# A change to a kernel

A Trainium2 kernel in raw Bass. Each change is traced through the code before it is run; then its result is given, and at the end why.

## The inputs

From the reference program:

~~~python
D_MODEL = 1024
BATCH = 1
SEQ = 512
DEPTH = 1
GRID_W = 64
CTX_LEN = 256
D_MIX = D_MODEL
GLA_WIDTH = D_MIX // 2
POOL_WIDTH = D_MIX - GLA_WIDTH
GLA_HEADS = 4
GLA_DV = GLA_WIDTH // GLA_HEADS
GLA_DK = GLA_DV // 2
GLA_QK = GLA_HEADS * GLA_DK
GATE_RANK = 16
GATE_NORMALIZER = 16.0
GLA_CHUNK = 64
POOL_GROUPS = 4
POOL_GC = POOL_WIDTH // POOL_GROUPS
POOL_WINDOWS = (2, 4, 8, 16)
N_EXPERTS = 32
TOP_K = 4
D_FF = D_MODEL
SWIGLU_LIMIT = 7.0
SWIGLU_ALPHA = 1.702
EXPERT_BLOCK = 128
N_MOD = 6
EPS = 1e-6
D_IN = 2 * GLA_QK + 2 * GLA_WIDTH + 2 * GATE_RANK + POOL_WIDTH
SPLIT_POINTS = (GLA_QK, 2 * GLA_QK, 2 * GLA_QK + GLA_WIDTH, 2 * GLA_QK + 2 * GLA_WIDTH,
                2 * GLA_QK + 2 * GLA_WIDTH + GATE_RANK, 2 * GLA_QK + 2 * GLA_WIDTH + 2 * GATE_RANK)
DEPTH_2 = 2
PLE_DIM = 256
ROPE_THETA = 10000.0
NORM_EPS = 1e-6
Q_BLOCK = 128
RET_WIDTH = D_MODEL // 2
RET_HEADS = 8
RET_HEAD_DIM = RET_WIDTH // RET_HEADS
RET_CHUNK = 128
S5_GROUP = 16
S5_STATE = 64
def setup_inputs(seed=0):
    out = dict(first_inputs(seed))
    for name, value in second_inputs(seed + 1).items():
        if name != "x":
            out[name + "_2"] = value
    return out
def setup_inputs(seed=0):
    import zlib
    import numpy as np
    out = dict(_drawn_inputs(seed))
    spreads = {}
    factors = {'gla_norm_w': 4.098, 'b_gu': 5.493, 'b_down': 6.488, 'diff_lambda_q1_2': 6.033}
    for name, (base, spread) in spreads.items():
        noise = np.random.default_rng([zlib.crc32(name.encode()), seed]).standard_normal(out[name].shape)
        drawn = base * np.exp(spread * noise) if base else spread * noise
        out[name] = __import__('jax').numpy.asarray(drawn.astype(out[name].dtype))
    for name, factor in factors.items():
        out[name] = (out[name] * factor).astype(out[name].dtype)
    return out
~~~

## The kernel

This version passes the check below. Parts that the changes do not touch are left out, as marked.

~~~python
import numpy as np
import concourse.bass as bass
from concourse import mybir
F32 = mybir.dt.float32
F32R = mybir.dt.float32r
BF16 = mybir.dt.bfloat16
I32 = mybir.dt.int32
U32 = mybir.dt.uint32
ALU = mybir.AluOpType
ACT = mybir.ActivationFunctionType
AX = mybir.AxisListType
EPS = 1e-6
# ... lines 13 to 105 left out
        self.u, self.limit, self.squares, self.loop = 0, None, 2, None
    def wait_ge(self, sem, value):
        if value > self.seen.get(sem, 0):
            self.seen[sem] = value
            if self.loop is None:
                self.e.wait_ge(sem, value)
            else:
                j, per, after = self.loop
                self.e.wait_ge(sem, j * per.get(sem, 0) + value)
                self.e.sem_inc(after, 1)
# ... lines 116 to 128 left out
    def free(self, name):
        if not self.at.known:
            self.frees.setdefault(name, []).append((self.sem, self.n))
# ... lines 132 to 143 left out
class Vector(Side):
    def tt(self, o, x, y, op, key=None):
        self.own()
        self.inc(self.e.tensor_tensor(o, x, y, op), key)
# ... lines 148 to 153 left out
    def stt(self, o, x, s, y, op0, op1, key=None):
        self.own()
        self.inc(self.e.scalar_tensor_tensor(out=o, in0=x, scalar=s, in1=y, op0=op0, op1=op1), key)
    def copy(self, o, x, key=None):
        self.own()
        self.inc(self.e.tensor_copy(o, x), key)
# ... lines 160 to 171 left out
class Scalar(Side):
    def act(self, o, x, f, key=None, bias=None, scale=None, accum=None):
        kw = {}
        if bias is not None:
            kw["bias"] = bias
        if scale is not None:
            kw["scale"] = scale
        if accum is not None:
            kw["accum_out"] = accum
        self.own()
        self.inc(self.e.activation(o, x, f, **kw), key)
    def copy(self, o, x, key=None):
        self.act(o, x, ACT.Copy, key)
class Tensor(Side):
# ... lines 186 to 193 left out
    def bank(self, name, held=(), at=None):
        b = at
        while b is None:
            b = self.turn % 8
            self.turn += 1
            if b in held or b in self.inuse:
                b = None
        self.banks[name] = b
        self.prev[name] = self.cur.get(b)
        self.cur[b] = name
        return b
    def claim(self, name):
        for sem, value in self.frees.get(self.prev[name], ()):
            self.wait_ge(sem, value)
    def mm(self, o, l_, r_, start, stop, key=None, count=False):
        ins = self.e.matmul(o, l_, r_, start=start, stop=stop, skip_group_check=True)
        if count or key is not None:
# ... lines 211 to 216 left out
    def tp(self, o, x, key=None, count=False):
        k = x.shape[0]
        ins = self.e.transpose(o, x, self.ident[0:k, 0:k])
        if count or key is not None:
            self.inc(ins, key)
# ... lines 222 to 227 left out
        self.before = slot[3]
# ... lines 229 to 252 left out
def build(nc, ins, out):
    TOFF, _ = table_offsets()
    I = ins
# ... lines 256 to 270 left out
    PB = [PS[:, i * 512:(i + 1) * 512] for i in range(8)]
# ... lines 272 to 289 left out
    def pe(*key):
        return s_pe, at_pe[key]
    def dve(*key):
        return s_dve, at_dve[key]
    def act(*key):
        return s_act, at_act[key]
    def pool(*key):
        return s_pool, at_pool[key]
    def loaded(name):
        return s_ld.get(name), n_ld.get(name, 0)
    def load(q, name, dst, src, first=True):
        if name not in s_ld:
            s_ld[name] = sem("s_ld_" + name)
        if not at_pe.known:
            n_ld[name] = n_ld.get(name, 0) + 16
        q.e.dma_start(dst, src).then_inc(s_ld[name], 16)
    def a(lo, n, shape=None):
        v = ar[:, lo:lo + n]
        return v if shape is None else v.rearrange("p (a b) -> p a b", b=shape)
    def r(lo, n, shape=None):
        v = arr[:, lo:lo + n]
        return v if shape is None else v.rearrange("p (a b) -> p a b", b=shape)
# ... lines 312 to 315 left out
    def hk(k):
        return H[:, k * 512:(k + 1) * 512]
    def bank_of(name):
        return PB[banks[name]] if name in banks else PB[0]
# ... lines 320 to 328 left out
    def fetch(s, st, i):
        w = st.pieces[i]
        if w.before is not None:
# ... lines 332 to 340 left out
    def conv_hi(q, st, i):
        if i < len(st.units) and (q.limit is None or i < q.limit):
# ... lines 343 to 347 left out
            q.inc(q.e.activation(h, raw, ACT.Copy), (st.tag, "hi", i))
    def conv_lo(q, st, i):
        if i < len(st.units) and (q.limit is None or i < q.limit):
# ... lines 351 to 354 left out
            q.inc(q.e.tensor_tensor(lo, raw, h.bitcast(F32), ALU.subtract), (st.tag, "lo", i))
# ... lines 356 to 427 left out
    X = main_stream("x", [x for x in OLD if x not in LENT])
    l_in, l_out = I["ret_s5_w_in_2"][0], I["ret_s5_w_out_2"][0]
    HCH = [512, 512, 256, 128]
    def plan_x(w, kt, lo, n):
        kp = SLOT // n
        for k in range(0, kt, kp):
            if len(X.pieces) == 30:
                for x in LENT:
                    x[3] = ("all", "lent back")
                X.slots = list(reversed(LENT)) + X.slots
            g = min(kp, kt - k)
            X.plan(lambda w=w, k=k, g=g, lo=lo, n=n: wsrc(w[k * 128:(k + g) * 128, :], lo, n), g, n)
    def plan_ffn(l):
        for f in range(2):
            lo = f * 1408
            for n in HCH:
                plan_x(I["ffn_w_gate_2"][l], 8, lo, n)
                plan_x(I["ffn_w_up_2"][l], 8, lo, n)
                lo += n
            for c in range(2):
# ... lines 448 to 456 stand in the diff
    for c in range(2):
        plan_x(l_out, 8, c * 512, 512)
    plan_ffn(0)
    plan_ple(0)
    for c in range(6):
        plan_x(I["diff_w_qkv_2"][0], 8, c * 512, 512)
    for c in range(2):
        plan_x(I["diff_w_o_2"][0], 8, c * 512, 512)
    plan_ffn(1)
    plan_ple(1)
    def dense_units(st, u0, n_units, conv, q, last, between):
        for i in range(n_units):
# ... lines 469 to 471 left out
            if between is not None:
                between(i)
# ... lines 474 to 478 left out
    def dense(q, conv, st, widths, kt, evac, mode="fm", ntile=4, between=None):
        for c, width in enumerate(widths):
            nt = (width // 128) if mode == "fm" else ntile
            n_u = units_of(width, kt)
            def last(c=c, nt=nt):
                for m in range(nt):
                    evac(c, m)
            dense_units(st, q.u, n_u, conv, q, last, between if c == 0 else None)
            q.u += n_u
    def dense_pe(p, st, name, widths, x_of, kt, mode="fm", ntile=4, n=512, after=None, between=None):
        for c, width in enumerate(widths):
# ... lines 490 to 493 left out
            while k0 < kt:
                u, h, l_ = take_unit(p, st)
                last = k0 + u.kt == kt
                for m in range(nt):
# ... lines 498 to 503 left out
                    for k in range(u.kt):
# ... lines 505 to 507 left out
                        if mode == "fm":
                            xh, xl, tok = x_of(kk)
                            if tok is not None:
# ... lines 511 to 514 left out
                        else:
                            xh, xl, tok = x_of(kk, m)
                            if tok is not None:
# ... lines 518 to 520 left out
                    if last and after is not None:
# ... lines 522 to 525 left out
                if between is not None and c == 0:
                    between(i)
# ... lines 528 to 549 left out
    for l in range(2):
        vec(f"mix{l}", r2(I["norm_mix_2"][l], 8), 8)
        vec(f"ffn{l}", r2(I["norm_ffn_2"][l], 8), 8)
        vec(f"ple{l}", r2(I["norm_ple_2"][l], 8), 8)
# ... lines 554 to 563 left out
    def load_sp(s):
        load(s, "kc", KC[:, :], I["tabs"][:, 0:256])
        load(s, "x", xt, I["x"][0].rearrange("(t p) d -> p t d", p=128))
        load(s, "ctx", ct, I["ctx"][0].rearrange("(t p) d -> p t d", p=128))
    def load_act(q):
        for name, at, n, half, src in R1:
            load(q, "rows", rows[at:at + n, half * 128:half * 128 + 128], src)
    def load_pe(p):
        p.wait_ge(*loaded("kc"))
        p.wait_ge(*loaded("x"))
        for k in range(8):
            b = p.bank(("xt", k))
            p.claim(("xt", k))
            for t in range(4):
                p.tp(PB[b][:, t * 128:(t + 1) * 128], xt[:, t, k * 128:(k + 1) * 128], ("xt", k) if t == 3 else None)
        p.wait_ge(*loaded("ctx"))
        for k in range(8):
            b = p.bank(("ct", k))
            p.claim(("ct", k))
            for t in range(2):
                p.tp(PB[b][:, t * 128:(t + 1) * 128], ct[:, t, k * 128:(k + 1) * 128], ("ct", k) if t == 1 else None)
        b = p.bank("cols")
        p.wait_ge(*loaded("rows"))
        p.claim("cols")
        p.tp(PB[b][:, 0:n0], rows[0:n0, 0:128])
        p.tp(PB[b][:, n0:n0 + 48], rows[0:48, 128:256], "cols")
    def load_dve(v):
        for k in range(8):
            v.wait_ge(*pe("xt", k))
            v.copy(hk(k), bank_of(("xt", k))[:, :])
# ... lines 594 to 615 left out
    def sumsq_pe(p, tag, nk, T, sq, mat=None, held=()):
        b = p.bank(("sumsq", tag), held)
        for k in range(nk):
# ... lines 619 to 621 left out
            p.mm(PB[b][:, 0:T], ones if mat is None else mat, sq[k % 2][:, 0:T], k == 0, k == nk - 1, ("sumsq", tag, k))
    def root1_dve(v, tag, nk, T, r_, scale):
        v.wait_ge(*pe("sumsq", tag, nk - 1))
        v.ts(r_, bank_of(("sumsq", tag))[:, 0:T], scale, EPS, ALU.mult, ALU.add, ("var", tag))
# ... lines 626 to 632 left out
    def ada_pe(p, c):
# ... lines 634 to 656 left out
        for j in range(4):
            p.tp(PB[b][:, 2 * j:2 * j + 2], mr[:, j * 128:(j + 1) * 128], ("adat", c) if j == 3 else None)
# ... lines 659 to 681 left out
    def mod_act(q):
# ... lines 683 to 685 left out
        sumsq_act(q, "x", hk, 8, 512, sq1)
# ... lines 687 to 692 left out
        for k in range(8):
            for s, dst in ((0, HNh[:, k, 0:512]), (1, HNh[:, k, 512:768])):
                q.wait_ge(*dve("hn scaled", s, k))
                q.act(dst, ntmp[s][:, 0:dst.shape[-1]], ACT.Identity, ("hn high", s, k), bias=M(0, k, s))
# ... lines 697 to 702 left out
    def mod_dve(v):
# ... lines 704 to 713 left out
        for k in range(8):
            for s in range(2):
                n, r_ = (512, rx) if s == 0 else (256, rc)
                src = hk(k) if s == 0 else HC[:, k, :]
                cols_ = slice(0, 512) if s == 0 else slice(512, 768)
                x = ntmp[s][:, 0:n]
                v.stt(x, src, gm[:, s, k:k + 1], r_, ALU.mult, ALU.mult, ("hn scaled", s, k))
                v.wait_ge(*act("hn high", s, k))
                v.stt(HNl[:, k, cols_], x, M(0, k, s), HNh[:, k, cols_].bitcast(F32), ALU.add, ALU.subtract,
# ... lines 723 to 740 left out
    def proj_pe(p):
        bs = [p.bank(("qk", m)) for m in range(6)]
        for u_ in range(4):
            u, h, l_ = take_unit(p, W)
            p.wait_ge(*W.lo(u.i))
            for m in range(4):
                ms = slice(m * 128, (m + 1) * 128)
                for k in range(2):
                    kk = 2 * u_ + k
                    p.wait_ge(*dve("hn", 0, kk))
# ... lines 751 to 754 left out
                if m >= 2:
                    for k in range(2):
                        kk = 2 * u_ + k
                        p.wait_ge(*dve("hn", 1, kk))
# ... lines 759 to 824 left out
    def pool_pe(p):
# ... lines 826 to 838 left out
        p.wait_ge(*loaded("wpool"))
# ... lines 840 to 861 left out
    def gates_pe(p):
        p.wait_ge(*loaded("wgk"))
# ... lines 864 to 869 left out
    def gates_dve(v):
# ... lines 871 to 880 left out
        v.wait_ge(*loaded("scan"))
# ... lines 882 to 897 left out
        q.act(f1, f1, ACT.Exp, scale=-1.0)
# ... lines 899 to 930 left out
        q.act(KM, QM, ACT.Exp, scale=-1.0 / 16)
        q.act(QM, QM, ACT.Exp, scale=1.0 / 16)
# ... lines 933 to 1037 left out
    def gla_dve(v):
        for ht in range(2):
            for d in range(2):
# ... lines 1041 to 1047 left out
                v.wait_ge(*loaded("mask"))
# ... lines 1049 to 1060 left out
                for i, n in enumerate(ORDER[d]):
# ... lines 1062 to 1066 left out
                    nxt = lastslot if i < 3 else ((i - 3) if d == 0 else 7 - (i - 3))
# ... lines 1068 to 1102 left out
    def square_act(q, tag, k):
        q.wait_ge(*dve("resid", tag, k))
        if k >= q.squares:
            q.wait_ge(*pe("ssq", tag, k - q.squares))
# ... lines 1107 to 1149 left out
    def resid(v, name, gcol=None, tag=None):
        def f(c, m):
            kk = c * 4 + m
            v.wait_ge(*pe(name, c, m))
            b = bank_of((name, c, m))[:, :]
            if gcol is None:
                v.tt(hk(kk), b, hk(kk), ALU.add, ("resid", tag, kk))
            else:
                v.stt(hk(kk), b, gcol(kk), hk(kk), ALU.mult, ALU.add, ("resid", tag, kk))
            v.free((name, c, m))
            if tag is not None:
                v.jobs.append(square_dve(v, tag, kk))
# ... lines 1162 to 1166 left out
    def none(c, m):
# ... lines 1168 to 1173 left out
    def split_dve(v, tag, hl, src, nk=8):
        for k in range(nk):
            v.wait_ge(*act("high", tag, k))
# ... lines 1177 to 1197 left out
    def biases_dve(v):
        yield
        yield
        v.wait_ge(*loaded("bias"))
# ... lines 1202 to 1267 left out
    def router_pe(p):
# ... lines 1269 to 1273 left out
        p.wait_ge(*loaded("router"))
# ... lines 1275 to 1321 left out
    def route_dve(v):
# ... lines 1323 to 1337 left out
        for name in ("tri", "iota", "tok", "pmod", "sel"):
            v.wait_ge(*loaded("t_" + name))
# ... lines 1340 to 1425 left out
    def halves_dve(v, z, name, hi, lo):
        v.wait_ge(*z.act("high", *name))
# ... lines 1428 to 1430 left out
        p.bank(name, at=0)
        p.claim(name)
        p.bank(name, at=1)
# ... lines 1434 to 1462 left out
    def gu_pe(p, z, e, i, what, lhs, after=None):
# ... lines 1464 to 1583 left out
    per, which = {}, [0]
# ... lines 1585 to 1632 left out
    def loop_dve(v):
        def body(x):
            x.copy(SELJ[0:96, :], SELX[0:96, bass.ds(x.loop[0] + 1, 1)].to_broadcast([96, 128]), "sel")
            for i in range(NUNIT):
                conv_lo(x, LW, i)
            xturn_dve(x, LOOP, "x", 0)
            for k in range(8):
                next_unit(x, conv_lo, LW)
            gate_dve(x, LOOP, "x")
            for k in range(8):
                next_unit(x, conv_lo, LW)
            up_dve(x, LOOP, "x")
            halves_dve(x, LOOP, ("at", "x"), ATh, ATl)
            for k in range(8):
                next_unit(x, conv_lo, LW)
        looped(v, "v", body)
    def loop_act(q):
        def body(x):
            for i in range(NUNIT):
                conv_hi(x, LW, i)
            xturn_act(x, LOOP, "x", 0)
            for k in range(8):
                next_unit(x, conv_hi, LW)
            gate_act(x, LOOP, "x")
            for k in range(8):
                next_unit(x, conv_hi, LW)
            halves_act(x, LOOP, ("at", "x"), ATh)
            for k in range(8):
                next_unit(x, conv_hi, LW)
# ... lines 1662 to 1672 left out
    def xw(lo, n, shape=None):
        v = place(ARENA + 10240 + lo, n)
        return v if shape is None else v.rearrange("p (a b) -> p a b", b=shape)
# ... lines 1676 to 1697 left out
    def combine_act(q):
        def gated(t):
            for k in range(8):
                if k % 4 == 0:
                    q.wait_ge(*pe("yt", t, k // 4))
                if t >= 2:
                    q.wait_ge(*dve("combined", t - 2))
                q.act(TM[t % 2][:, k, :], bank_of(("yt", t, k // 4))[:, (k % 4) * 128:(k % 4 + 1) * 128], ACT.Copy,
                      ("gated", t), scale=M(5, k))
                q.free(("yt", t, k // 4))
            q.wait_ge(*dve("combined", t))
            if t >= 2:
                q.wait_ge(*pe("ssq0", t - 2))
            q.act(SQC[t % 2], h_rows(t), ACT.Square, ("square0", t))
        for t in range(4):
# ... lines 1713 to 1715 left out
            q.act(YA[t % 2], RW[(t % 2) * 4], ACT.Copy, ("weighted", t), scale=WTS[:, 4 * t:4 * t + 1])
            if t:
                gated(t - 1)
        gated(3)
    def combine_dve(v):
# ... lines 1721 to 1723 left out
        def added(t):
            v.wait_ge(*act("gated", t))
            v.tt(h_rows(t), TM[t % 2], h_rows(t), ALU.add, ("combined", t))
        for t in range(4):
            ya = YA[t % 2]
            v.wait_ge(*act("weighted", t))
            for k in range(1, 4):
                i, x = 4 * t + k, (t % 2) * 4 + k
                v.wait_ge(s_rw[x], 16 * (t // 2 + 1))
                v.stt(ya, RW[x], WTS[:, i:i + 1], ya, ALU.mult, ALU.add, ("summed", t, k))
# ... lines 1734 to 1736 left out
    def combine_pe(p):
# ... lines 1738 to 1747 left out
        for t in range(4):
            for h in range(2):
# ... lines 1750 to 1753 left out
                for k in range(4):
                    kk = 4 * h + k
                    p.tp(PB[b][:, k * 128:(k + 1) * 128], YA[t % 2][:, kk * 128:(kk + 1) * 128],
# ... lines 1757 to 1761 left out
    HN2h, HN2l = r(0, 4096, 512), r(4096, 4096, 512)
    sq2 = [a(21504, 512), a(22016, 512)]
    ACC, dgn, RB = a(22528, 512), a(23040, 512, 128), a(23552, 512)
    scaled = a(23040, 512)
    rtn = SM[:, 80:88]
    def hn(tag):
        return lambda k: (HN2h[:, k, :], HN2l[:, k, :], dve("hn", tag, k))
    def hn_tm(tag):
        return lambda k, m: (HN2h[:, k, m * 128:(m + 1) * 128], HN2l[:, k, m * 128:(m + 1) * 128], dve("hn", tag, k))
    def first_act(q):
        for k in range(8):
            q.wait_ge(*dve("combined", 3))
            q.act(HN2h[:, k, :], hk(k), ACT.Copy, ("hn high", "mix0", k), scale=g12[:, k:k + 1])
# ... lines 1775 to 1778 left out
    def first_dve(v):
        for k in range(8):
            v.wait_ge(*act("hn high", "mix0", k))
            v.stt(HN2l[:, k, :], hk(k), g12[:, k:k + 1], HN2h[:, k, :].bitcast(F32), ALU.mult, ALU.subtract,
                  ("hn", "mix0", k))
        v.wait_ge(*pe("ssq0", 3))
        S = bank_of("ssq0")[:, 0:8].rearrange("p (t s) -> p t s", s=2)
# ... lines 1786 to 1800 left out
        def f(i):
            if i == 0:
                for name, dg in (("dg2", dg2), ("dg1", dg1)):
                    b = p.bank(("rms", name))
                    p.wait_ge(*dve(name))
                    p.claim(("rms", name))
                    for m in range(4):
                        p.mm(PB[b][:, m * 128:(m + 1) * 128], ones, dg[:, m, :], m == 0, m == 3,
                             ("rms", name) if m == 3 else None)
        return f
    def first_beside_act(q):
        def f(i):
            if i == 0:
                q.wait_ge(*pe("rms", "dg2"))
                q.copy(RBr, bank_of(("rms", "dg2"))[:, :], ("r", "mix0"))
                q.free(("rms", "dg2"))
        return f
    def first_beside_dve(v):
        def f(i):
            if i == 0:
                v.wait_ge(*loaded("t_sin"))
                v.wait_ge(*loaded("t_cos"))
                v.wait_ge(*act("r", "mix0"))
                v.tt(rotc["cos"], rotc["cos"], RBr, ALU.mult)
                v.tt(rotc["sin"], rotc["sin"], RBr, ALU.mult)
                v.wait_ge(*pe("rms", "dg1"))
                for k in range(8):
                    v.stt(hk(k), hk(k), C("nfin", k), bank_of(("rms", "dg1"))[:, :], ALU.mult, ALU.mult)
                v.free(("rms", "dg1"))
        return f
    def gain_of(tag):
        return lambda k: C(tag, k)
    def carried_dve(v, tag, gain, kk):
        if gain is not None:
            v.wait_ge(*act("hn high", tag, kk))
            v.stt(HN2l[:, kk, :], hk(kk), gain(kk), HN2h[:, kk, :].bitcast(F32), ALU.mult, ALU.subtract,
                  ("hn", tag, kk))
        v.wait_ge(*act("sq", tag, kk))
        if kk:
            v.tt(ACC, ACC, sq2[kk % 2], ALU.add, ("acc", tag, kk))
    def carried_act(q, tag, gain):
        def f(c, m):
            kk = 4 * c + m
            q.wait_ge(*dve("resid", tag, kk))
            if gain is not None:
                q.act(HN2h[:, kk, :], hk(kk), ACT.Copy, ("hn high", tag, kk), scale=gain(kk))
            if kk >= 3:
                q.wait_ge(*dve("acc", tag, kk - 2))
            q.act(sq2[kk % 2] if kk else ACC, hk(kk), ACT.Square, ("sq", tag, kk))
        return f
    def resid2(v, name, tag=None, gain=None, r=None):
        def f(c, m):
            kk = 4 * c + m
            v.wait_ge(*pe(name, c, m))
            b = bank_of((name, c, m))[:, :]
            if r is None:
                v.tt(hk(kk), b, hk(kk), ALU.add, ("resid", tag, kk))
            else:
                v.tt(scaled, b, r, ALU.mult)
                v.tt(hk(kk), scaled, hk(kk), ALU.add, ("resid", tag, kk))
            v.free((name, c, m))
            if tag is not None:
                if m:
                    carried_dve(v, tag, gain, kk - 1)
                if m == 3:
                    carried_dve(v, tag, gain, kk)
        return f
# ... lines 1868 to 1884 left out
        def f(i):
            if i == 0:
                sums_pe(p, tag)
            if i == 1:
                b = p.bank(("rms", tag))
                p.wait_ge(*dve("dg", tag))
                p.claim(("rms", tag))
                for m in range(4):
                    p.mm(PB[b][:, m * 128:(m + 1) * 128], ones, dgn[:, m, :], m == 0, m == 3,
                         ("rms", tag) if m == 3 else None)
        return f
    def beside_act(q, tag):
        def f(i):
            if i == 0:
                root_act(q, tag)
            if i == 1:
                q.wait_ge(*pe("rms", tag))
                q.copy(RB, bank_of(("rms", tag))[:, :], ("r", tag))
                q.free(("rms", tag))
        return f
    def beside_dve(v, tag, then=None):
        def f(i):
            if i == 0:
                root_dve(v, tag)
                for m in range(4):
                    v.ts(dgn[:, m, :], ident, rtn[:, 2 * m:2 * m + 1], None, ALU.mult, None, ("dg", tag))
            if i == 1:
                v.wait_ge(*act("r", tag))
                if then is not None:
                    then()
        return f
    rotc = {"cos": BPT[:, 0:512], "sin": BPT[:, 512:1024], "rot": BPT[:, 1024:1152]}
    rtmp = a(20480, 512)
    def rot_load(g):
        for name in ("cos", "sin", "rot"):
            o_, n_ = TOFF[name]
            load(g, "t_" + name, rotc[name], I["tabs"][:, o_:o_ + n_])
    def rot_again(g):
        g.wait_ge(*dve("rotated", ("k3", 0, 3)))
        for name in ("cos", "sin"):
            o_, n_ = TOFF[name]
            load(g, "again_" + name, rotc[name], I["tabs"][:, o_:o_ + n_])
    def rot_scale(v):
        for name in ("cos", "sin"):
            v.wait_ge(*loaded("again_" + name))
            v.tt(rotc[name], rotc[name], RB, ALU.mult)
    def rotate_pe(p, key, x):
        b = p.bank(("rot", key))
        p.wait_ge(*loaded("t_rot"))
# ... lines 1934 to 1949 left out
        def f(c, m):
            q.wait_ge(*pe(name, c, m))
            q.copy(dst(c, m), bank_of((name, c, m))[:, :], ("to rotate", (name, c, m)))
            q.free((name, c, m))
            q.jobs.append(rotate_act(q))
# ... lines 1955 to 1957 left out
    def leave_act(q, name, dst, col, rooted):
        def f(c, m):
            if m % 2 == 0:
                q.wait_ge(*dve(*rooted))
                q.wait_ge(*pe(name, c, m))
                q.act(dst(c, m), bank_of((name, c, m))[:, :], ACT.Copy, (name, c, m), scale=col(m))
                q.free((name, c, m))
        return f
    def leave_dve(v, name, dst, col):
        def f(c, m):
            if m % 2 == 1:
                v.wait_ge(*pe(name, c, m))
                v.ts(dst(c, m), bank_of((name, c, m))[:, :], col(m), None, ALU.mult, None, (name, c, m))
                v.free((name, c, m))
        return f
    def leave_times(v, name, dst, r):
        def f(c, m):
            v.wait_ge(*pe(name, c, m))
            v.tt(dst(c, m), bank_of((name, c, m))[:, :], r, ALU.mult, (name, c, m))
            v.free((name, c, m))
        return f
    def then_act(q, name, dst, f_):
        def f(c, m):
            q.wait_ge(*dve(name, c, m))
            q.act(dst(c, m), dst(c, m), f_, (name, c, m))
        return f
    def leave_as(q, name, dst, f_):
        def f(c, m):
            q.wait_ge(*pe(name, c, m))
            q.act(dst(c, m), bank_of((name, c, m))[:, :], f_, (name, c, m))
            q.free((name, c, m))
        return f
# ... lines 1990 to 2002 left out
    def s5_load(g):
        load(g, "s5p", lraw[:, 0:64], I["s5_lambda_re_2"][0])
        load(g, "s5p", lraw[:, 64:128], I["s5_lambda_re_2"][0])
        load(g, "s5p", lraw[:, 128:192], I["s5_lambda_im_2"][0])
        load(g, "s5p", lraw[:, 192:256], I["s5_lambda_im_2"][0])
        load(g, "s5p", dl, I["s5_log_step_2"][0:1, :].to_broadcast([128, 32]))
        for lo, dst, nm in ((0, B0, "s5_b_re_2"), (64, B0, "s5_b_im_2"), (64, BI, "s5_b_re_2"), (0, BI, "s5_b_im_2")):
            load(g, "s5b", dst[lo:lo + 64, :, :], I[nm][0].rearrange("g p c -> p g c"))
        for lo, nm in ((0, "s5_c_re_2"), (64, "s5_c_im_2")):
            load(g, "s5c", cr[:, :, lo:lo + 64], I[nm][0].rearrange("(j g) c p -> (g c) j p", g=8))
# ... lines 2013 to 2038 left out
    def power(v, dst, X, XI_, i, sign, key=None):
        v.tt(tmp, XI_, bc(sl(AI, i)), ALU.mult)
        v.tt(dst, X, bc(sl(AR, i)), ALU.mult)
        v.tt(dst, dst, tmp, ALU.add if sign > 0 else ALU.subtract, key)
    def sincos_dve(v, x, s, c, name):
# ... lines 2044 to 2048 left out
        for cst in (C1, C2, C3):
            v.stt(TA, XX, -cst, TA, ALU.mult, ALU.add)
# ... lines 2051 to 2055 left out
    def sincos_act(q, s, name):
        q.wait_ge(*dve("angle", name))
        q.act(s, TA, ACT.Sin)
        q.act(TB, TA, ACT.Sin, ("sines", name), scale=0.5)
        yield
    def s5_prep_dve(v):
# ... lines 2062 to 2079 left out
        for i in range(2, 9):
# ... lines 2081 to 2083 left out
            v.tt(sl(AR, i), TA, TB, ALU.subtract)
# ... lines 2085 to 2100 left out
        v.tt(FI, TA, TB, ALU.subtract)
        v.tt(FR, FR, DD, ALU.mult)
        v.tt(FI, FI, DD, ALU.mult)
        v.wait_ge(*loaded("s5b"))
# ... lines 2105 to 2112 left out
        v.tt(PI_, PI_, tmp, ALU.subtract)
# ... lines 2114 to 2124 left out
        v.wait_ge(*loaded("t_b16"))
# ... lines 2126 to 2143 left out
    def s5_prep_act(q):
        yield
        q.wait_ge(*loaded("s5p"))
# ... lines 2147 to 2164 left out
    def s5_prep_pe(p):
        yield
        b = p.bank("s5 l")
        p.wait_ge(*loaded("s5p"))
# ... lines 2169 to 2178 left out
        p.wait_ge(*loaded("s5c"))
# ... lines 2180 to 2184 left out
        p.wait_ge(*loaded("t_jm"))
# ... lines 2186 to 2211 left out
    def ret_pe(p):
        p.slow.append(s5_prep_pe(p))
        dense_pe(p, X, "q3", [512], hn("mix0"), 8, after=rot_after(p, "q3", lambda c, m: Q3[:, m, :]),
                 between=first_beside_pe(p))
# ... lines 2216 to 2247 left out
    def group_norm_pe(p, pr):
        b = p.bank(("gn mean", pr))
        p.wait_ge(*loaded("t_b64"))
# ... lines 2251 to 2289 left out
    def heads_pe(p):
        for ch in range(3):
# ... lines 2292 to 2294 left out
            for pr in range(4):
                p.tp(PB[b][:, pr * 128:(pr + 1) * 128], K3[:, pr, ch * 128:(ch + 1) * 128], name if pr == 3 else None)
# ... lines 2297 to 2341 left out
    def decayed_dve(v):
        v.wait_ge(*loaded("t_qdec"))
        v.tt(QD.rearrange("p a (c t) -> p a c t", t=128), Q3.rearrange("p a (c t) -> p a c t", t=128),
             QD_.rearrange("p (a t) -> p a t", t=128).unsqueeze(2).to_broadcast([128, 4, 4, 128]), ALU.mult, "qd")
    def heads_dve(v):
        v.wait_ge(*loaded("t_kdec"))
# ... lines 2348 to 2351 left out
        v.wait_ge(*loaded("t_cdec"))
        for ch in range(3):
            v.wait_ge(*pe("rs", ch))
            for pr in range(4):
# ... lines 2356 to 2358 left out
                else:
                    v.stt(RS[:, ch, pr, :], RS[:, ch - 1, pr, :], CD[:, pr:pr + 1], pu, ALU.mult, ALU.add, "states")
            v.free(("rs", ch))
        v.wait_ge(*loaded("t_dt"))
# ... lines 2363 to 2397 left out
    def s5_in_pe(p):
# ... lines 2399 to 2407 left out
        for s_ in range(8):
# ... lines 2409 to 2411 left out
            for j in range(4):
                p.tp(PB[b][0:64, j * 128:(j + 1) * 128], U3[:, j, s_::8], name if j == 3 else None)
        p.wait_ge(*act("un", 7))
        for g0 in range(0, 32, 8):
# ... lines 2416 to 2418 left out
            for g in range(8):
                p.tp(PB[b][:, g * 64:(g + 1) * 64], ar[0:64, (g0 + g) * 128:(g0 + g + 1) * 128],
# ... lines 2421 to 2453 left out
    def s5_scan_dve(v):
# ... lines 2455 to 2457 left out
        while m_ < 64:
# ... lines 2459 to 2464 left out
            v.tt(WR_[:, :, m_:2 * m_], x1, x2, ALU.subtract)
# ... lines 2466 to 2477 left out
        v.tt(VV, VV, VI, ALU.subtract)
# ... lines 2479 to 2526 left out
    def glu_act(q):
        split_act(q, "ss", sp, lambda k: SS3[:, k, :], 4)
        dense(q, conv_hi, X, [512], 4, leave_as(q, "glu", lambda c, m: a(2048 + m * 512, 512), ACT.Sigmoid))
    def glu_dve(v):
        split_dve(v, "ss", sp, lambda k: SS3[:, k, :], 4)
        def f(c, m):
            v.wait_ge(*act("glu", 0, m))
            v.tt(MX2[:, 4 + m, :], SS3[:, m, :], a(2048 + m * 512, 512), ALU.mult, ("glu", m))
        dense(v, conv_lo, X, [512], 4, f)
    def mixed_act(q):
        split_act(q, "mix2", mxp, lambda k: MX2[:, k, :])
        dense(q, conv_hi, X, [512, 512], 8, carried_act(q, "ffn0", gain_of("ffn0")))
    def mixed_dve(v):
        split_dve(v, "mix2", mxp, lambda k: MX2[:, k, :])
        dense(v, conv_lo, X, [512, 512], 8, resid2(v, "out2", "ffn0", gain_of("ffn0")))
    AH, AL = r(8192, 5632, 512), r(13824, 5632, 512)
# ... lines 2543 to 2547 left out
            for kk, n in zip((0, 4, 8, 10), HCH):
                if m < n // 128:
                    held[f, kk, m] = at_
                    at_ = (f, kk + m)
    def ffn_pe(p, l):
        x = hn(f"ffn{l}")
        for f in range(2):
            kk = 0
            for n in HCH:
# ... lines 2557 to 2563 stand in the diff
            for n in HCH:
                gate, up = ("gate", l, f, kk), ("up", l, f, kk)
                def ev_g(c, m):
                    q.wait_ge(*dve("gate in", l, f, kk + m))
                    q.act(sg[m], sg[m], ACT.Silu, (gate, m))
                def ev_u(c, m):
                    if f:
                        q.wait_ge(*pe(("fdown", l, 0), 1, 3))
                    q.wait_ge(*dve("gated", l, f, kk + m))
                    q.act(AH[:, kk + m, :], sg[m], ACT.Copy, ("hidden", l, f, kk + m))
# ... lines 2574 to 2580 stand in the diff
            for n in HCH:
                gate, up = ("gate", l, f, kk), ("up", l, f, kk)
                def ev_u(c, m):
                    v.wait_ge(*act(gate, m))
                    v.wait_ge(*pe(up, c, m))
                    v.tt(sg[m], sg[m], bank_of((up, c, m))[:, :], ALU.mult, ("gated", l, f, kk + m))
                    v.free((up, c, m))
                    v.wait_ge(*act("hidden", l, f, kk + m))
                    v.tt(AL[:, kk + m, :], sg[m], AH[:, kk + m, :].bitcast(F32), ALU.subtract, ("hidden", l, f, kk + m))
                def ev_g(c, m):
                    v.wait_ge(*pe(gate, c, m))
                    if held[f, kk, m] is not None:
                        v.wait_ge(*act("hidden", l, *held[f, kk, m]))
                    v.tt(sg[m], bank_of((gate, c, m))[:, :], RB, ALU.mult, ("gate in", l, f, kk + m))
                    v.free((gate, c, m))
                dense(v, conv_lo, X, [n], 8, ev_g, between=beside_dve(v, f"ffn{l}") if f + kk == 0 else None)
# ... lines 2597 to 2647 stand in the diff
    nlam, slc = a(21256, 1), a(21258, 1)
    lv_ = ar[0:1, 20992:21248].rearrange("p (i d) -> p i d", d=64)
    ls, le = ar[0:1, 21250:21252], a(21252, 2)
    def lam_act(q):
        q.wait_ge(*dve("hn", "mix1", 7))
        for i, nm in enumerate(("diff_lambda_q1_2", "diff_lambda_k1_2", "diff_lambda_q2_2", "diff_lambda_k2_2")):
            load(q, "lam", lv_[:, i, :], I[nm])
        yield
        q.wait_ge(*dve("lam sums"))
        q.act(ls, ls, ACT.Exp, "lam")
        yield
        yield
    def lam_dve(v):
        yield
        v.wait_ge(*loaded("lam"))
# ... lines 2663 to 2669 left out
        v.tt(nlam, le[:, 1:2], le[:, 0:1], ALU.subtract)
# ... lines 2671 to 2681 left out
    def qkv_pe(p):
        p.jobs.append(lam_pe(p))
        dense_pe(p, X, "q8", [512, 512], hn("mix1"), 8, after=rot_after(p, "q8", lambda c, m: Q8[:, c * 4 + m, :]),
                 between=beside_pe(p, "mix1"))
        dense_pe(p, X, "k8", [512, 512], hn("mix1"), 8, after=rot_after(p, "k8", lambda c, m: K8[:, c * 4 + m, :]))
        dense_pe(p, X, "v8", [512, 512], hn_tm("mix1"), 8, mode="tm")
        p.finish_jobs()
    def qkv_act(q):
        q.jobs.append(lam_act(q))
        dense(q, conv_hi, X, [512, 512], 8, rot_act(q, "q8", lambda c, m: Q8[:, c * 4 + m, :]),
              between=beside_act(q, "mix1"))
        dense(q, conv_hi, X, [512, 512], 8, rot_act(q, "k8", lambda c, m: K8[:, c * 4 + m, :]))
        dense(q, conv_hi, X, [512, 512], 8,
# ... lines 2695 to 2697 left out
    def qkv_dve(v):
        v.jobs.append(lam_dve(v))
        dense(v, conv_lo, X, [512, 512], 8, rot_dve(v, "q8", lambda c, m: Q8[:, c * 4 + m, :]),
              between=beside_dve(v, "mix1", lambda: rot_scale(v)))
        dense(v, conv_lo, X, [512, 512], 8, rot_dve(v, "k8", lambda c, m: K8[:, c * 4 + m, :]))
        dense(v, conv_lo, X, [512, 512], 8,
# ... lines 2704 to 2725 left out
    def masked_pe(p, u):
        i = u % 4
        for s_ in range(2):
            p.wait_ge(*loaded("t_caus"))
# ... lines 2730 to 2739 left out
    def exps_act(q, u):
# ... lines 2741 to 2745 left out
        for s_ in range(2):
            q.act(EE[p][s_][:, 0:nk], PB[2 * p + s_][:, 0:nk], ACT.Exp, ("exp", u),
                  bias=mxc[p][:, s_:s_ + 1], scale=0.125, accum=dnc[p][:, s_:s_ + 1])
# ... lines 2749 to 2796 left out
    def head_act(q, h):
# ... lines 2798 to 2807 left out
        q.copy(OHL[0][:, h, :], OO[:, h, :], ("high", "oo", h))
        yield
    def head_dve(v, h):
# ... lines 2811 to 2818 left out
        v.stt(OO[:, h, :], OO[:, h, :], slc, rrh, ALU.mult, ALU.mult, ("head", h))
        v.wait_ge(*act("high", "oo", h))
        v.tt(OHL[1][:, h, :], OO[:, h, :], OHL[0][:, h, :].bitcast(F32), ALU.subtract, ("parts", "oo", h))
# ... lines 2822 to 2842 left out
                q.jobs.append(head_act(q, (n - 2) // 4))
            q.step()
        q.finish_jobs()
    def attn_dve(v):
        for n in range(34):
            if 1 <= n < 33:
                weights_dve(v, n - 1)
            if n < 32:
                exps_dve(v, n)
            if n >= 2 and n % 4 == 1:
                v.jobs.append(head_dve(v, (n - 2) // 4))
            v.step()
        v.finish_jobs()
    ob_ = [a(16384, 1024), a(17408, 1024)]
    dgo = a(18432, 1024, 128)
    def out_tiles_pe(p):
        for t in range(4):
            for h in range(2):
                name = ("tile out", t, h)
                b = p.bank(name)
                for k in range(4):
                    p.wait_ge(*dve("resid", "fin2", 4 * h + k))
                    p.wait_ge(*dve("gains out"))
                    if k == 0:
                        p.claim(name)
                    p.mm(PB[b][:, k * 128:(k + 1) * 128], hk(4 * h + k)[:, t * 128:(t + 1) * 128], dgo[:, 4 * h + k, :],
                         k == 0, k == 3, name if k == 3 else None)
            if t == 0:
                sums_pe(p, "fin2")
    def gains_dve(v):
        for k in range(8):
            v.ts(dgo[:, k, :], ident, C("fin2", k), None, ALU.mult, None, "gains out")
    def out_tiles_act(q):
        root_act(q, "fin2")
        for t in range(4):
# ... lines 2878 to 2881 left out
            q.act(ob_[t % 2][:, 512:1024], bank_of(("tile out", t, 1))[:, :], ACT.Copy, ("tile out", t),
                  scale=rtn[:, 2 * t:2 * t + 1])
            q.free(("tile out", t, 1))
    def out_tiles_dve(v):
        root_dve(v, "fin2")
        for t in range(4):
# ... lines 2888 to 2890 left out
            v.ts(ob_[t % 2][:, 0:512], bank_of(("tile out", t, 0))[:, :], rtn[:, 2 * t:2 * t + 1], None, ALU.mult, None,
                 ("tile out", t))
            v.free(("tile out", t, 0))
    def program_pe(p):
# ... lines 2895 to 2898 left out
        all_wait(p, "proj")
# ... lines 2900 to 2924 left out
        dense_pe(p, X, "glu", [512], of_parts("ss", sp), 4)
        all_wait(p, "glu done")
        dense_pe(p, X, "out2", [512, 512], of_parts("mix2", mxp), 8)
# ... lines 2928 to 2932 left out
        dense_pe(p, X, "oproj", [512, 512], of_parts("oo", OHL), 8)
# ... lines 2934 to 2936 left out
    def program_act(q):
# ... lines 2938 to 2941 left out
        all_wait(q, "proj")
# ... lines 2943 to 2957 left out
        for i in range(NUNIT):
            conv_hi(q, X, i)
# ... lines 2960 to 2974 left out
        ple_act(q, 0, "mix1", gain_of("mix1"))
# ... lines 2976 to 2978 left out
        dense(q, conv_hi, X, [512, 512], 8, carried_act(q, "ffn1", gain_of("ffn1")))
# ... lines 2980 to 2982 left out
    def program_dve(v):
# ... lines 2984 to 2987 left out
        all_wait(v, "proj")
# ... lines 2989 to 3004 left out
        for i in range(NUNIT):
            conv_lo(v, X, i)
# ... lines 3007 to 3021 left out
        ple_dve(v, 0, "mix1", gain_of("mix1"))
# ... lines 3023 to 3025 left out
        dense(v, conv_lo, X, [512, 512], 8, resid2(v, "oproj", "ffn1", gain_of("ffn1")))
# ... lines 3027 to 3030 left out
    def program_pool(g):
        all_wait(g, "cols")
        zero_pool(g)
        all_wait(g, "proj")
# ... lines 3035 to 3041 left out
        g.wait_ge(*loaded("zero"))
        loop_pool(g)
        combine_pool(g)
        rot_load(g)
        s5_load(g)
        all_wait(g, "ret in")
        ret_load(g)
        rot_again(g)
        all_wait(g, "ret qd")
        all_wait(g, "ret done")
# ... lines 3052 to 3058 stand in the diff
            if i == N_FIRST + NRING:
                s.wait_ge(*loaded("zero"))
            if i == N_LAST and at_pe.known:
                last_id[0] = s.e.value_load(SI[0:1, 0:1], min_val=0, max_val=31)
            fetch(s, W, i)
        for i in range(10):
            fetch(s, X, i)
        rows_stored(s)
        barrier_of(s, "experts done")
# ... lines 3068 to 3070 left out
        for t in range(4):
            s.wait_ge(*act("tile out", t))
            s.wait_ge(*dve("tile out", t))
            s.e.dma_start(out[0, t * 128:(t + 1) * 128, :], ob_[t % 2]).then_inc(s_out[t % 2], 16)
        for s_ in s_out:
            s.wait_ge(s_, 32)
    LOOPS.update(p=(s_lp, lt_pe), v=(s_lv, lt_dve), a=(s_la, lt_act), g=(s_lg, lt_pool), s=(None, Table()))
# ... lines 3078 to 3103 left out
_INS = ["x", "c", "ctx", "c_ctx", "w_ada", "b_ada", "norm_mix_w", "norm_mlp_w", "w_in", "w_gk_f", "b_gk_f", "w_gk_b",
        "b_gk_b", "gla_norm_w", "w_pool", "pool_scale", "w_out", "w_router", "b_router", "w_gu", "b_gu", "w_down",
        "b_down", "final_norm_w", "p_2", "norm_mix_2", "norm_ffn_2", "norm_ple_2", "ret_s5_w_in_2", "ret_s5_w_out_2",
# ... lines 3107 to 3109 left out
        "ple_w_proj_2", "ple_w_gate_2", "final_norm_2"]
# ... lines 3111 to 3126 left out
~~~

## The check

Each version is built for the chip and then run in the instruction-level simulator with its race detector on. The run must end, and the outputs must be finite and agree with the reference within bounds. A version can fail by a data race, a semaphore race, a deadlock, NaN or inf, wrong values, a read of memory that it has not written, or a refusal by the build. The simulator fills memory that was never written with NaN and refuses most reads of bytes that still belong to an earlier tile.

## Change 1, to the kernel above

~~~diff
--- before.py
+++ after.py
@@ -448,9 +448,9 @@
                 plan_x(I["ffn_w_down_2"][l][f * 1408:(f + 1) * 1408, :], 11, c * 512, 512)
     def plan_ple(l):
         for c in range(2):
+            plan_x(I["ple_w_proj_2"][l], 2, c * 512, 512)
+        for c in range(2):
             plan_x(I["ple_w_gate_2"][l], 8, c * 512, 512)
-        for c in range(2):
-            plan_x(I["ple_w_proj_2"][l], 2, c * 512, 512)
     for c in range(5):
         plan_x(l_in, 8, c * 512, 512)
     plan_x(I["s5_w_glu_2"][0], 4, 0, 512)
@@ -2557,7 +2557,8 @@
                 dense_pe(p, X, ("gate", l, f, kk), [n], x, 8, between=beside_pe(p, f"ffn{l}") if f + kk == 0 else None)
                 dense_pe(p, X, ("up", l, f, kk), [n], x, 8)
                 kk += n // 128
-            dense_pe(p, X, ("fdown", l, f), [512, 512], lambda k, f=f: (AH[:, k, :], AL[:, k, :], dve("hidden", l, f, k)), 11)
+            dense_pe(p, X, ("fdown", l, f), [512, 512], lambda k, f=f: (AH[:, k, :], AL[:, k, :], dve("hidden", l, f, k)), 11,
+                     between=embedding_pe(p, l) if f else None)
     def ffn_act(q, l):
         for f in range(2):
             kk = 0
@@ -2574,7 +2575,8 @@
                 dense(q, conv_hi, X, [n], 8, ev_g, between=beside_act(q, f"ffn{l}") if f + kk == 0 else None)
                 dense(q, conv_hi, X, [n], 8, ev_u)
                 kk += n // 128
-            dense(q, conv_hi, X, [512, 512], 11, carried_act(q, f"ple{l}", gain_of(f"ple{l}")) if f else none)
+            dense(q, conv_hi, X, [512, 512], 11, carried_act(q, f"ple{l}", gain_of(f"ple{l}")) if f else none,
+                  between=embedding_act(q, l) if f else None)
     def ffn_dve(v, l):
         for f in range(2):
             kk = 0
@@ -2597,51 +2599,81 @@
                 dense(v, conv_lo, X, [n], 8, ev_u)
                 kk += n // 128
             if f:
-                dense(v, conv_lo, X, [512, 512], 11, resid2(v, ("fdown", l, 1), f"ple{l}", gain_of(f"ple{l}"), RB))
+                dense(v, conv_lo, X, [512, 512], 11, resid2(v, ("fdown", l, 1), f"ple{l}", gain_of(f"ple{l}"), RB),
+                      between=embedding_dve(v, l))
             else:
                 dense(v, conv_lo, X, [512, 512], 11, resid2(v, ("fdown", l, 0), None, None, RB))
-    pt = a(8192, 1024, 256)
-    pp = (r(9216, 1024, 512), r(10240, 1024, 512))
+    pt = a(19456, 1024, 256)
+    pp = (r(20480, 1024, 512), r(19456, 1024, 512))
     SG = a(11264, 4096, 512)
-    tp1 = [a(15360, 512), a(15872, 512)]
+    PJ = a(15360, 4096, 512)
+    def embedding_load(q, l):
+        q.wait_ge(*dve("hidden", l, 1, 10))
+        load(q, f"p{l}", pt, I["p_2"][l, 0].rearrange("(t p) d -> p t d", p=128))
+    def embedding_pe(p, l):
+        def f(i):
+            if i == 3:
+                p.wait_ge(*loaded(f"p{l}"))
+                for k in range(2):
+                    name = ("pt", l, k)
+                    b = p.bank(name)
+                    p.claim(name)
+                    for t in range(4):
+                        p.tp(PB[b][:, t * 128:(t + 1) * 128], pt[:, t, k * 128:(k + 1) * 128], name if t == 3 else None)
+        return f
+    def embedding_act(q, l):
+        def f(i):
+            if i == 3:
+                for k in range(2):
+                    q.wait_ge(*pe("pt", l, k))
+                    q.copy(pp[0][:, k, :], bank_of(("pt", l, k))[:, :], ("pt", l, k))
+        return f
+    def embedding_dve(v, l):
+        def f(i):
+            if i == 3:
+                v.wait_ge(*pe("pt", l, 1))
+                for k in range(2):
+                    v.wait_ge(*act("pt", l, k))
+                    v.tt(pp[1][:, k, :], bank_of(("pt", l, k))[:, :], pp[0][:, k, :].bitcast(F32), ALU.subtract,
+                         ("pt", l, k))
+                    v.free(("pt", l, k))
+        return f
     def ple_pe(p, l):
+        dense_pe(p, X, ("proj", l), [512, 512], lambda k: (pp[0][:, k, :], pp[1][:, k, :], dve("pt", l, k)), 2)
         dense_pe(p, X, ("pgate", l), [512, 512], hn(f"ple{l}"), 8, between=beside_pe(p, f"ple{l}"))
-        p.wait_ge(*loaded(f"p{l}"))
-        for k in range(2):
-            name = ("pt", l, k)
-            b = p.bank(name)
-            p.claim(name)
-            for t in range(4):
-                p.tp(PB[b][:, t * 128:(t + 1) * 128], pt[:, t, k * 128:(k + 1) * 128], name if t == 3 else None)
-        dense_pe(p, X, ("proj", l), [512, 512], lambda k: (pp[0][:, k, :], pp[1][:, k, :], dve("pt", l, k)), 2)
     def ple_act(q, l, nxt, gain):
-        q.wait_ge(*dve("hn", f"ple{l}", 7))
-        load(q, f"p{l}", pt, I["p_2"][l, 0].rearrange("(t p) d -> p t d", p=128))
-        dense(q, conv_hi, X, [512, 512], 8, then_act(q, ("pgate", l), lambda c, m: SG[:, c * 4 + m, :], ACT.Sigmoid),
-              between=beside_act(q, f"ple{l}"))
-        for k in range(2):
-            q.wait_ge(*pe("pt", l, k))
-            q.copy(pp[0][:, k, :], bank_of(("pt", l, k))[:, :], ("pt", l, k))
-        dense(q, conv_hi, X, [512, 512], 2, carried_act(q, nxt, gain))
+        carried = carried_act(q, nxt, gain)
+        def ev_g(c, m):
+            kk = 4 * c + m
+            q.wait_ge(*dve("pgate in", l, kk))
+            q.act(SG[:, kk, :], SG[:, kk, :], ACT.Sigmoid, ("pgate", l, kk))
+            if m:
+                carried(c, m - 1)
+            if m == 3:
+                carried(c, m)
+        dense(q, conv_hi, X, [512, 512], 2, leave_as(q, ("proj", l), lambda c, m: PJ[:, c * 4 + m, :], ACT.Copy))
+        dense(q, conv_hi, X, [512, 512], 8, ev_g, between=beside_act(q, f"ple{l}"))
     def ple_dve(v, l, nxt, gain):
-        dense(v, conv_lo, X, [512, 512], 8, leave_times(v, ("pgate", l), lambda c, m: SG[:, c * 4 + m, :], RB),
-              between=beside_dve(v, f"ple{l}"))
-        for k in range(2):
-            v.wait_ge(*act("pt", l, k))
-            v.tt(pp[1][:, k, :], bank_of(("pt", l, k))[:, :], pp[0][:, k, :].bitcast(F32), ALU.subtract, ("pt", l, k))
-            v.free(("pt", l, k))
-        def ev_p(c, m):
-            kk = c * 4 + m
-            v.wait_ge(*pe(("proj", l), c, m))
-            v.wait_ge(*act(("pgate", l), 1, 3))
-            v.tt(tp1[m % 2], bank_of((("proj", l), c, m))[:, :], SG[:, kk, :], ALU.mult)
-            v.free((("proj", l), c, m))
-            v.tt(hk(kk), hk(kk), tp1[m % 2], ALU.add, ("resid", nxt, kk))
+        def gated(kk):
+            v.wait_ge(*act("pgate", l, kk))
+            v.wait_ge(*act(("proj", l), kk // 4, kk % 4))
+            v.tt(SG[:, kk, :], SG[:, kk, :], PJ[:, kk, :], ALU.mult)
+            v.tt(hk(kk), hk(kk), SG[:, kk, :], ALU.add, ("resid", nxt, kk))
+        def ev_g(c, m):
+            kk = 4 * c + m
+            v.wait_ge(*pe(("pgate", l), c, m))
+            v.tt(SG[:, kk, :], bank_of((("pgate", l), c, m))[:, :], RB, ALU.mult, ("pgate in", l, kk))
+            v.free((("pgate", l), c, m))
             if m:
+                gated(kk - 1)
+            if m > 1:
+                carried_dve(v, nxt, gain, kk - 2)
+            if m == 3:
+                gated(kk)
                 carried_dve(v, nxt, gain, kk - 1)
-            if m == 3:
                 carried_dve(v, nxt, gain, kk)
-        dense(v, conv_lo, X, [512, 512], 2, ev_p)
+        dense(v, conv_lo, X, [512, 512], 2, none)
+        dense(v, conv_lo, X, [512, 512], 8, ev_g, between=beside_dve(v, f"ple{l}"))
     Q8 = a(8192, 4096, 512)
     K8 = a(12288, 4096, 512)
     V8 = a(16384, 4096, 1024)
@@ -3052,7 +3084,9 @@
         lend(g)
         all_wait(g, "s5 done")
         all_wait(g, "glu done")
+        embedding_load(g, 0)
         all_wait(g, "qkv done")
+        embedding_load(g, 1)
     def program_sp(s):
         load_sp(s)
         for i in range(len(W.pieces)):
~~~

### Trace

1. Hunks in order.
 - `plan_ple`: the proj pieces now precede the gate pieces in stream X.
 - `ffn_pe`/`ffn_act`/`ffn_dve`: fdown for f=1 gets `between=embedding_*`.
 - Buffers: `pt` moves to 19456..20480, `pp[0]` to 20480..21504 and `pp[1]` to 19456..20480. `SG` keeps 11264..15360, `PJ` is new at 15360..19456, and `tp1` goes.
 - New `embedding_load`, with semaphore `p{l}`, and new `embedding_pe`/`embedding_act`/`embedding_dve`, with keys and banks `("pt", l, k)`.
 - `ple_*`: proj runs first and goes to PJ by `leave_as`. pgate runs second, and the residual plus `carried_*` move into its evacuation.
 - `program_pool`: two loads are added.

2. Stream order. The plan gives proj c=0,1 (kt 2), then gate c=0,1 (kt 8). `ple_pe`, `ple_act` and `ple_dve` each run proj then pgate with the same widths and kt, so all three engines consume units in the planned order. This closes.

3. Does the load of `pt` overwrite live bytes? `AH` is 8192..13824 and `AL` is 13824..19456, so `pt` starts where `AL` ends. The definition of `sg` is left out. If it lies above 19456, its last user is covered: `embedding_load` waits `dve("hidden", l, 1, 10)`. HCH gives kk 0-3, 4-7, 8-9 and 10, so 10 is the last hidden tile, and its DVE subtract is the last read of `sg`. That key is set by `("hidden", l, f, kk + m)`. sq2 (21504), ACC (22528), dgn (23040) and RB (23552) lie above `pp[0]`. This closes on the printed lines.

4. `pp[1]` shares bytes with `pt`. Can DVE overwrite `pt` before PE has transposed it? PE sets `("pt", l, 0)` and `("pt", l, 1)` on the fourth transpose of each, and DVE first runs `v.wait_ge(*pe("pt", l, 1))`. The Trainium skill's tensor engine page says matmuls complete in program order, so that count covers all eight reads. This closes.

5. Does `i == 3` occur? fdown has kt 11 and width 512. In the W stream a 512-wide unit holds two k (`kk = 2 * u_ + k`). With the same unit size, X has six units, i = 0..5. `units_of` is left out, so this is taken as likely. At i=3 PE waits for the pool load, which waits for hidden 10, issued by DVE before fdown. ACT waits pe pt, and DVE waits pe pt and then act pt. Nothing in that chain waits on a later item, so no cycle is seen.

6. Bank use of pt. ACT reads bank k, DVE waits `act("pt", l, k)` before reading the same bank, then frees it, so the two engines never meet in one bank. The next holder claims through that free. This closes.

7. PJ, 15360..19456, covers part of AL. ACT writes PJ after `pe(("proj", l), c, m)`, and proj follows every fdown matmul on PE, so the AL reads are done. PJ ends where `pp[1]` begins, so proj operands are untouched while c=1 of proj still reads them. `SG` is written after pgate c=0, later still. Key `(("proj", l), kk // 4, kk % 4)` matches the one `leave_as` sets. This closes.

8. ACT/DVE interlock in pgate, by hand for c=0.
 - m=0: DVE writes "pgate in" 0; ACT runs sigmoid 0.
 - m=1: DVE writes in 1 and runs gated(0), giving resid 0. ACT runs sigmoid 1, then carried(0,0) waits resid 0.
 - m=2: DVE writes in 2, runs gated(1), then carried_dve(0) waits "hn high" 0 and "sq" 0, both from ACT's m=1.
 - m=3: DVE writes in 3, runs gated(2), carried_dve(1), gated(3), carried_dve(2) and carried_dve(3). ACT carried(0,3) waits acc 1, issued by DVE before gated(3).
 For c=1, kk=4, ACT waits acc 2, already issued. No deadlock.

9. What does carried now write, and who still reads those bytes? `carried_act` with a gain runs `q.act(HN2h[:, kk, :], hk(kk), ACT.Copy, ("hn high", tag, kk), ...)`, and `carried_dve` writes `HN2l[:, kk, :]`. The moving operand of pgate is `hn(f"ple{l}")`, which returns `HN2h[:, k, :], HN2l[:, k, :]`: the same buffers, offsets 0..4096 and 4096..8192.
 For l=0 the call is `ple_act(q, 0, "mix1", gain_of("mix1"))`, and likewise on DVE, so the gain is not None and the writes happen.

10. Trip by trip for l=0. pgate has widths [512, 512], kt 8. Chunk c=0 reads HN2 k=0..7 and gives output tiles 0..3. Its evacuation runs right after that chunk: `evac(c, m)` inside `last`. At m=1 ACT writes HN2h[:, 0, :], and by the end of c=0 tiles 0..3 of HN2h and HN2l hold mix1 values. Chunk c=1 must read tiles 0..7 of the ple0 values again, starting at k=0.

11. Does any line hold those writes until PE finishes c=1? ACT's writes wait on `dve("resid", "mix1", kk)`. That rests on `act("pgate", l, kk)`, `dve("pgate in", l, kk)` and `pe(("pgate", l), 0, m)`, plus proj. All are c=0 events. The unit conversions can only wait on units already consumed, and the evacuation of c=0 comes before the steps of c=1's units. Holding it for c=1 would also need units converted by that same ACT queue later. PE's waits in c=1 on `dve("hn", "ple0", k)` are already met. So nothing orders PE's c=1 reads against these writes.

12. Was this covered before? The old `ple_act` ran carried in the proj dense, whose `pe(("proj", l), c, m)` came after both pgate chunks; moving proj in front removed that order. In fdown and oproj the matmul operands are AH/AL and OHL, so their carried calls do not touch their own operands. For c=1 the writes to tiles 4..7 follow the last matmuls and are safe. The second `ple` call's gain is in a left-out line and is not needed.

13. Consequence. The ACT write to HN2h[:, 0..3, :] and PE's c=1 reads are unordered accesses to the same SBUF bytes, as are DVE's writes to HN2l. Where ACT is early, the second half of the gate also comes from mix1-scaled values, so wrong values would follow; the missing order exists on every schedule.

14. Weighing. The new pt path, the overlay of `pp[1]` and the interlock hold on the printed lines; the unit count of step 5 is a small open point. The unordered overwrite of the ple0 normalised tiles during pgate c=1 of layer 0 is certain, and the race detector should meet it before any output comparison. Forecast: a data race, with wrong values as the second candidate.

Verdict before the run: it fails with a data race (chance of passing: 4 in 100).

### Result

The version failed with a data race.

~~~text
RaceCondition: Single-core race (core 0)
WRITE(arena_r_50) without proper synchronization with prior op READ(arena_r_50) which is PE instruction #9734, but this WRITE is only synchronized with PE instructions through #9701.
Prior Instruction I-12284 :  PE Matmult out=[dt.float32@ps_set+1536:[[4096, 128], [1, 512]]] in=[dt.float32r@arena_r_50_set:[[24064, 128], [1, 512]], dt.float32r@ring_r_52_set+15744:[[18432, 128], [1, 128]]] start_tensor_calc=False stop_tensor_calc=False tile_size=(128, 128) tile_position=(0, 0) 
Current Instruction I-20175 : ACT Activation wait:S[s_act_done]>=1434 out=[dt.float32r@arena_r_50_set:[[24064, 128], [1, 512]]] in=[dt.float32@H_set:[[4096, 128], [1, 512]], 0, dt.float32@COLS_set+57:[[160, 128], [1, 1]], 0] func=ActivationFunctionType.Copy  update:S[s_act_done]++1
~~~

## Trying a fix

Steps 9 to 11 found it: the ACT `Copy` into `HN2h` (I-20175, `arena_r_50`) is ordered only through PE #9701, while matmul #9734 still reads it. The repair holds the `carried` calls of chunk 0 until chunk 1's first result on both engines; residuals stay in place.

~~~diff
--- before.py
+++ after.py
@@ -2648,7 +2648,10 @@
             q.wait_ge(*dve("pgate in", l, kk))
             q.act(SG[:, kk, :], SG[:, kk, :], ACT.Sigmoid, ("pgate", l, kk))
-            if m:
+            if c and m == 0:
+                for k in range(4):
+                    carried(0, k)
+            if c and m:
                 carried(c, m - 1)
-            if m == 3:
+            if c and m == 3:
                 carried(c, m)
         dense(q, conv_hi, X, [512, 512], 2, leave_as(q, ("proj", l), lambda c, m: PJ[:, c * 4 + m, :], ACT.Copy))
@@ -2667,10 +2670,14 @@
             if m:
                 gated(kk - 1)
-            if m > 1:
+            if c and m == 0:
+                for k in range(4):
+                    carried_dve(v, nxt, gain, k)
+            if c and m > 1:
                 carried_dve(v, nxt, gain, kk - 2)
             if m == 3:
                 gated(kk)
-                carried_dve(v, nxt, gain, kk - 1)
-                carried_dve(v, nxt, gain, kk)
+                if c:
+                    carried_dve(v, nxt, gain, kk - 1)
+                    carried_dve(v, nxt, gain, kk)
         dense(v, conv_lo, X, [512, 512], 2, none)
         dense(v, conv_lo, X, [512, 512], 8, ev_g, between=beside_dve(v, f"ple{l}"))
~~~

Result (1, 0) follows every read of tiles 0 to 5, as the last unit likely holds only tiles 6 and 7. ACT reaches the wait through `"pgate in"` 4. ACT's square 3 waits `"acc"` 1, which DVE issues from squares 0 and 1, so no cycle appears. The main risk is a hidden overlap: `PJ` covers `dgo`, which is safe only if the left-out call of `gains_dve` follows `ple_dve`. A pass is likelier. Chance of passing: 79 in 100.

The patched version failed with a data race.

~~~text
RaceCondition: Single-core race (core 0)
WRITE(arena_49) without proper synchronization with prior op WRITE(arena_49) which is DVE instruction #2537, but this WRITE is only synchronized with DVE instructions through #2531.
Prior Instruction I-28520 : DVE TensorScalarPtr wait:S[s_dve_done]>=2536 out=[dt.float32@arena_49_set+18432:[[24064, 128], [1, 128]]] in=[dt.float32@KC_set:[[256, 128], [1, 128]], dt.float32@COLS_set+81:[[160, 128], [1, 1]]] op0=AluOpType.mult reverse0=False op1=AluOpType.bypass reverse1=False apply_transpose=False is_tensor_scalar_addr=False is_scalar_tensor_tensor=False is_tensor_tensor_scan=False negate_second_output=False  update:S[s_dve_done]++1
[cut]
~~~

### A second try, on top of the first

The first fault is gone, and another that it hid now shows: the overlap named in the forecast. DVE #2537 reads the identity in `KC` and a column of `COLS` and writes 128 words at 18432, which is `dgo[:, 0, :]` in `gains_dve`. The change's `PJ = a(15360, 4096, 512)` spans 15360 to 19456, so its tile 6 starts at 18432. The later write is cut from the message; it is likely ACT's `leave_as` copy into `PJ`, as it is synchronized only through DVE #2531. So `gains_dve` likely runs before `ple_dve`, and the copies would also destroy the gains. The two need separate words. The call is not printed, so `dgo` moves to 8192 to 9216, vacated by the old `pt` and below `SG` at 11264.

~~~diff
--- before.py
+++ after.py
@@ -2894,5 +2894,5 @@
         v.finish_jobs()
     ob_ = [a(16384, 1024), a(17408, 1024)]
-    dgo = a(18432, 1024, 128)
+    dgo = a(8192, 1024, 128)
     def out_tiles_pe(p):
         for t in range(4):
~~~

`dgo` used to lie on `AL` tiles 9 and 10, which the last unit of `fdown` reads, so its writes already come after that product, and `AH` tiles 0 and 1 at the new place are dead by then. `PJ`, `SG`, `pt`, `pp` and `ob_` all stay clear of 8192 to 9216. The reuse of `PJ` bytes by `ob_` follows residual 7. A left-out user of the new place is the remaining risk; a pass is likely. Chance of passing: 88 in 100.

The patched version passed the check.

The pass confirms that both races are gone in the simulator; the first try was run alone and met the second race, and the patched version was not run on a chip. It cures both faults and keeps the change, giving up chunk 0's overlap, also for squares that never touch `HN2h`. Unit contents and the call of `gains_dve` were guesses. The second forecast's "which the last unit of `fdown` reads" is off: with two k per unit, that unit holds tile 10 alone.

## Why change 1 failed

Two rules decide. From the first message: a write to SBUF must be synchronized past every earlier PE read of its bytes. Before the change `carried_act` sat in the `proj` dense, behind both `pgate` chunks on PE.

From the second: two engines' writes to the same bytes need an order too, and values still to be read need bytes that no other value takes. `out_tiles_pe` reads the gains at the very end, and nothing else in the old gate and projection reached them: `SG` ended at 15360 and `tp1` at 16384. The new `PJ` runs to 19456 and took that protection away. The later writer is cut from the second message; that it is ACT's copy into `PJ` is inferred, and the pass after `dgo` alone was moved agrees with it. An order alone would not have been enough if the gains are written first, since the copies would then replace them.

A chip could be harmed by either: the Trainium skill's architecture overview says engines synchronize only through semaphores and calls unsynced concurrent access a real hazard. Wrong values there: not run.

The trace in hindsight. The forecast was right, and by the true cause. Steps 9 to 11 decided it.

Step 12 gives too strong a reason for c=1. ACT's writes to tiles 4 and 5 of `HN2h` come at m=1 and m=2, behind only `pe(("pgate", l), 1, 1)` and `pe(("pgate", l), 1, 2)`, so they do not follow the chunk's last matmuls. They are safe because PE takes those tiles in an earlier unit, if a unit holds two k as step 5 assumes. The patched version leans on the same fact for tiles 0 to 3.

Step 3 (the place of `sg`), step 5 (six units, from an unseen `units_of`), step 11 (when units are converted) and step 12 (`OHL`) rested on left-out lines. The patched version keeps `embedding_*` with `i == 3` and passes, which settles in the simulator that this step occurs, though not the exact count of units.

The trace named no second fault, and there was one. Step 7 compared `PJ` with `AL`, `pp[1]` and `SG` but not with `dgo = a(18432, 1024, 128)`, defined far below, whose words all lie inside it. The first try's forecast named that overlap as a risk, and its run showed the race.

To carry over. When residual work moves into the evacuation of a matmul that runs in several output chunks, check whether it rewrites an operand of that matmul that a later chunk still has to read. When a new buffer is placed, compare its range and the time it is in use with every other buffer in the arena, those defined for a later phase included, since a later phase may be prepared early. Shared bytes are fine where the uses are ordered and no value still to be read is lost.
